# A change to a kernel

A Trainium2 kernel in raw Bass. Each change is traced through the code before it is run; then its result is given, and at the end why.

## The inputs

From the reference program:

~~~python
D_MODEL = 1024
BATCH = 1
SEQ = 1024
DEPTH = 2
N_MIXERS = 3
EPS = 1e-6
D_FF = 4 * D_MODEL
MLSTM_HEADS = 4
MLSTM_DV = D_MODEL // MLSTM_HEADS
MLSTM_DQK = MLSTM_DV // 2
MLSTM_CHUNK = 128
GATE_SOFTCAP = 15.0
MLSTM_QK = MLSTM_HEADS * MLSTM_DQK
MLSTM_IN = 2 * MLSTM_QK + 2 * D_MODEL + 2 * MLSTM_HEADS
DIFF_HEADS = 8
DIFF_DH = D_MODEL // (2 * DIFF_HEADS)
DIFF_DV = 2 * DIFF_DH
Q_BLOCK = 128
ROPE_THETA = 10000.0
SSD_INNER = 2 * D_MODEL
SSD_HEADDIM = 64
SSD_HEADS = SSD_INNER // SSD_HEADDIM
SSD_GROUPS = 8
SSD_STATE = 128
SSD_CONV = 4
SSD_CHUNK = 128
SSD_BC = SSD_GROUPS * SSD_STATE
SSD_CONV_DIM = SSD_INNER + 2 * SSD_BC
SSD_IN = SSD_INNER + SSD_CONV_DIM + SSD_HEADS
kernel_name = 'hybrid_mlstm_diffattn_ssd_trunk'
~~~

The reference program's inputs, by name, type and shape:

~~~text
x: float32 [1, 1024, 1024]
ln_mix: float32 [2, 1024]
ln_mlp: float32 [2, 1024]
w_up: float32 [2, 1024, 4096]
w_down: float32 [2, 4096, 1024]
ln_f: float32 [1024]
mlstm_w_in: float32 [1, 1024, 3080]
mlstm_b_gate: float32 [1, 8]
mlstm_norm: float32 [1, 1024]
mlstm_w_out: float32 [1, 1024, 1024]
diff_w_in: float32 [1, 1024, 3072]
diff_lam: float32 [1, 4, 64]
diff_norm: float32 [1, 128]
diff_w_out: float32 [1, 1024, 1024]
ssd_w_in: float32 [0, 1024, 6176]
ssd_conv_w: float32 [0, 4, 4096]
ssd_conv_b: float32 [0, 4096]
ssd_dt_bias: float32 [0, 32]
ssd_A_log: float32 [0, 32]
ssd_D: float32 [0, 32]
ssd_norm: float32 [0, 2048]
ssd_w_out: float32 [0, 2048, 1024]
~~~

## The kernel

This version passes the check below. Parts that the changes do not touch are left out, as marked.

~~~python
import math
import concourse.bass as bass
from concourse import mybir
from contextlib import ExitStack
import numpy as np
D = 1024
S = 1024
P = 128
NT = D // P
HALF = S // 2
NB = S // P
DFF = 4 * D
MH = 4
MV = D // MH
MQ = MV // 2
AH = 8
EPS = 1e-6
CAP = 15.0
NEG = -1e30
# ... lines 20 to 25 stand in the diff
    inv = (np.float32(10000.0) ** (-np.arange(0, dh, 2, dtype=np.float32) / np.float32(dh))).astype(np.float32)
    ang = np.arange(S, dtype=np.float32)[None, :] * inv[:, None]
    c, s = np.cos(ang), np.sin(ang)
    return (np.concatenate([c, c, c, c], 0).astype(np.float32),
            np.concatenate([-s, s, -s, s], 0).astype(np.float32))
class Chain:
    def __init__(self, engine, sem):
        self.engine, self.sem, self.base, self.n = engine, sem, 0, 0
    def link(self, ins):
        ins.then_inc(self.sem, 1)
        self.n += 1
        self.engine.wait_ge(self.sem, self.base + self.n)
    def turn(self, start, index, per):
        self.base, self.n = start + index * per, 0
    def straight(self, start):
        self.base, self.n = start, 0
class Feed:
    def __init__(self, do, total):
        self.do, self.total, self.at = do, total, 0
    def __call__(self, n):
        end = min(self.at + n, self.total)
        self.do(self.at, end)
# ... lines 48 to 54 stand in the diff
    G_MIX = [1, 1 + 24 + 8 + 64]
    G_OUT = [g + 24 for g in G_MIX]
    G_MLP = [g + 8 for g in G_OUT]
    HID_OUT = [0, 80]
    HID_MLP = [16, 96]
    hspill = nc.dram_tensor("hspill", [P, NT, S], f32, kind="Internal").ap()
    with ExitStack() as ctx:
        def sem(name):
            return ctx.enter_context(nc.semaphore(name))
        def sb(name, shape, dt=f32, stack=ctx):
            return stack.enter_context(nc.sbuf_tensor(name, shape, dt))
        h = sb("h", [P, NT, S])
        rstd_bc = sb("rstd_bc", [P, 2, HALF])
        acc = sb("acc", [P, 2, HALF])
        relu = sb("relu", [P, 2, HALF])
        sq = sb("sq", [P, 2, HALF])
# ... lines 71 to 74 left out
        gain = sb("gain", [P, 5, NT])
# ... lines 76 to 78 left out
        small = sb("small", [P, 12, NB])
        rstd = sb("rstd", [P, NB])
# ... lines 81 to 87 stand in the diff
        w_lo = sb("w_lo", [P, 2, NT, P], f32r)
        with ExitStack() as s:
            fin = sb("fin", [P, NT, S], stack=s)
            fout = sb("fout", [P, NT, D], stack=s)
        act_hi = sb("act_hi", [P, NT, S], f32r)
        act_lo = sb("act_lo", [P, NT, S], f32r)
        with ExitStack() as s:
            x_tok = sb("x_tok", [P, NB, D], stack=s)
        with ExitStack() as s:
            m_next = sb("m_next", [P, 4, S], stack=s)
            m_cur = sb("m_cur", [P, 4, S], stack=s)
            mo = sb("mo", [P, 2, S], stack=s)
# ... lines 100 to 103 left out
            cb = sb("cb", [P, 8, P], stack=s)
        with ExitStack() as s:
            a_next = sb("a_next", [P, 3, S], stack=s)
            swap = sb("swap", [P, S], stack=s)
# ... lines 108 to 115 stand in the diff
            at = sb("at", [P, NB, P], stack=s)
        hid_hi = sb("hid_hi", [P, NT, S], f32r)
        hid_lo = sb("hid_lo", [P, NT, S], f32r)
# ... lines 119 to 132 left out
        o8 = sq[:, :, :].rearrange("p a b -> p (a b)").rearrange("p (n d) -> p n d", d=P)
        dps = ctx.enter_context(nc.psum_tensor("dps", [P, 2, HALF], f32))
        aps = ctx.enter_context(nc.psum_tensor("aps", [P, 4, HALF], f32))
# ... lines 136 to 142 stand in the diff
        half_done = sem("half_done")
        evac = sem("evac")
        act_ready = sem("act_ready")
        emit_hi = sem("emit_hi")
# ... lines 147 to 154 stand in the diff
        lam_sums, lam_exp = sem("lam_sums"), sem("lam_exp")
        gate_act, gate_dve = sem("gate_act"), sem("gate_dve")
        gt_done, gates_ready = sem("gt_done"), sem("gates_ready")
        rowsel_ready, rb_done, nm_ready = sem("rowsel_ready"), sem("rb_done"), sem("nm_ready")
# ... lines 159 to 165 stand in the diff
        vt_done, vt_ready = sem("vt_done"), sem("vt_ready")
# ... lines 167 to 173 stand in the diff
        @block.sync
        def _(sp):
            def load_panel(g, slot, src):
                sp.wait_ge(w_split, g - 1)
                sp.dma_start(w_raw[:, slot], src).then_inc(w_ld[slot], 16)
# ... lines 179 to 186 stand in the diff
            for j in range(2):
                sp.dma_start(w_raw[:, 0, :, 32 * j:32 * j + MH],
                             m_w[:, gcol0 + MH * j:gcol0 + MH * (j + 1)]
                             .rearrange("(t p) n -> p t n", p=P)).then_inc(gate_ld, 16)
            def mixer_loads(layer):
                def six(i, first=False):
                    g = G_MIX[layer] + 6 * i
                    for p in range(6):
                        if layer == 0:
                            w = m_w
                            base, step = [(1024, 256), (1152, 256), (512, 128), (0, 128),
# ... lines 198 to 204 left out
                        slot = (G_MIX[layer] + p) % 2
                        if first and layer == 0 and p == 0:
                            sp.dma_start(w_raw[:, slot], tiles(w, col)).then_inc(w_ld[slot], 16)
                        else:
                            load_panel(g + p, slot, tiles(w, col))
                        if first and p == 1:
                            sp.wait_ge(act_ready, 32 * layer + 16)
                            sp.dma_start(hspill, h[:, :, :]).then_inc(spilled, 16)
                six(0, True)
                with sp.Fori(1, 4) as i:
                    six(i)
                w = (m_w_out if layer == 0 else a_w_out)[0]
                for p in range(2):
# ... lines 218 to 224 stand in the diff
                        load_panel(G_OUT[layer] + 2 * i + p, (G_OUT[layer] + p) % 2,
                                   tiles(w, i * (2 * P) + p * P))
            def mlp_loads(layer):
                g0 = G_MLP[layer]
# ... lines 229 to 243 left out
            for n in range(NB):
                sp.wait_ge(f_out, 2 * n + 2)
                sp.dma_start(out_v[:, n], fout[:, n]).then_inc(out_st, 16)
            sp.wait_ge(out_st, 16 * NB)
# ... lines 248 to 253 stand in the diff
            nc.gpsimd.memset(ones[:, :], 1.0).then_inc(pool_chain, 1)
            pool.wait_ge(pool_chain, 4)
            nc.gpsimd.affine_select(out=ident[:, :], in_=ident[:, :], compare_op=ALU.not_equal,
                                    fill=1.0, base=0, pattern=[[-1, P]],
# ... lines 258 to 264 left out
            def split(g, slot, use, first=False):
                if not first:
                    pool.wait_ge(w_ld[slot], 16 * use)
                    pool.wait_ge(half_done, 2 * (g - 1))
                nc.gpsimd.tensor_tensor(w_hi[:, slot], w_raw[:, slot],
                                        ones[:, :].unsqueeze(1).broadcast_to([P, NT, P]),
                                        ALU.mult).then_inc(pool_chain, 1)
                pool.wait_ge(pool_chain, 5 + g)
                nc.gpsimd.tensor_tensor(w_lo[:, slot], w_raw[:, slot], w_hi[:, slot].bitcast(f32),
                                        ALU.subtract).then_inc(w_split, 1)
            pool.wait_ge(gate_ld, 32)
# ... lines 276 to 295 stand in the diff
                    last = nc.tensor.matmul(dps[:, half], w_hi[:, slot, k], rl, start=False,
                                            stop=(k == NT - 1))
                    if hook and k == 3:
                        hook()
                last.then_inc(half_done, 1)
            def dense(g0, slot0, start, end):
                for u in range(start, end):
                    p, half, k = u // 16, (u // 8) % 2, u % 8
                    g, slot = g0 + p, (slot0 + p) % 2
# ... lines 305 to 309 left out
                    nc.tensor.matmul(dps[:, half], w_hi[:, slot, k], rh, start=(k == 0), stop=False)
                    nc.tensor.matmul(dps[:, half], w_lo[:, slot, k], rh, start=False, stop=False)
                    last = nc.tensor.matmul(dps[:, half], w_hi[:, slot, k], rl, start=False, stop=(k == NT - 1))
                    if k == NT - 1:
# ... lines 314 to 319 stand in the diff
                last.then_inc(ss_done, 1)
            def broadcast_rstd(e):
                pe.wait_ge(rstd_ready, e + 1)
# ... lines 323 to 327 left out
            def first_panel(g, e, first=False):
                half_panel(g, g % 2, 0, act_hi, act_lo, act_ready, 16 * e, first=first)
# ... lines 330 to 340 stand in the diff
                A, H = (act_hi, act_lo), (hid_hi, hid_lo)
                first_panel(g0, e)
                panels(g0, s0, 2, *A, skip=1)
# ... lines 344 to 350 left out
                with pe.Fori(0, 3) as c:
                    down(c)
                    with pe.Fori(0, 4) as i:
                        panels(g0 + 16 * (c + 1) + 2 * i, s0, 2, *A)
# ... lines 355 to 361 stand in the diff
            for d in range(NT):
# ... lines 363 to 371 stand in the diff
            first_panel(G_GATE, 0, first=True)
            def gate_transposes():
# ... lines 374 to 378 left out
            def mlstm_core(hd, feed):
# ... lines 380 to 416 left out
                pe.wait_ge(hy_ready, hd + 1)
# ... lines 418 to 431 left out
            def attention_core(hd, a, feed):
                if a:
                    pe.wait_ge(oy_out, 2 * hd)
                pe.wait_ge(evac, 2 * (G_MIX[1] + 3 * hd + 3))
                for n in range(NB):
                    last = nc.tensor.transpose(mps[:, n // 4, (n % 4) * P:(n % 4 + 1) * P],
                                               a_next[:, 2, n * P:(n + 1) * P], ident[:, :])
# ... lines 439 to 444 stand in the diff
                        w = max(P * (m + 1), 2 * P)
                        for c in range(2):
                            if m >= 1:
                                pe.wait_ge(exp_done, 2 * (n - 1) + c + 1)
                            rows_ = slice(m * P, (m + 1) * P)
# ... lines 450 to 458 stand in the diff
                        m, n = s - 1, 8 * hd + s - 1
                        pe.wait_ge(comb_ready, n + 1)
# ... lines 461 to 479 left out
                pe.wait_ge(on_ready, hd + 1)
# ... lines 481 to 486 left out
            def two_heads(i, last=False):
                for a in range(2):
                    more = 0 if last and a else 3 * 16
                    g, slot = G_MIX[1] + 6 * i + 3 * (a + 1), (G_MIX[1] + 3 * (a + 1)) % 2
# ... lines 491 to 508 left out
        def _(act):
            for e, src in enumerate([ln_mix[0], ln_mlp[0], ln_mix[1], ln_mlp[1], ln_f]):
                act.dma_start(gain[:, e], src.rearrange("(t p) -> p t", p=P), allow_slow_non_contiguous=True).then_inc(const_ld, 16)
# ... lines 512 to 514 left out
            for j in range(2):
                act.dma_start(gbias[32 * j:32 * j + MH, 0:1],
                              m_b[0, MH * j:MH * (j + 1)].rearrange("(p t) -> p t", t=1)).then_inc(const_ld, 16)
            act.dma_start(lam[:, :, :], a_lam[0].partition_broadcast(P)).then_inc(const_ld, 16)
            act.wait_ge(const_ld, 16 * 10)
# ... lines 520 to 546 stand in the diff
                for d in range(NT):
                    for half in range(2):
                        emit(e, d, half, 16 * e + 2 * d + half,
                             evac, 2 * (g + d) + half + 1)
            def mlp(layer):
                g0 = G_MLP[layer]
                def up(c, f, u):
                    for half in range(2):
                        n = 64 * layer + 16 * c + 2 * f + half
                        act.wait_ge(evac, 2 * (g0 + 16 * c + f) + half + 1)
                        act.wait_ge(hid_ready, HID_MLP[layer] + 16 * c + 2 * f + half - 1)
# ... lines 558 to 564 stand in the diff
                            up(c, 2 * i + p, p)
                emissions(2 * layer + 2, g0 + 56)
            act.wait_ge(lam_sums, 1)
            nc.scalar.activation(lamc[:, 0:2], lamc[:, 2:4], ACT.Exp).then_inc(lam_exp, 1)
# ... lines 569 to 575 stand in the diff
                                         bias=gbias[32:32 + MH, 1:2]))
            ch.link(nc.scalar.activation(g_ex, g_tf, ACT.Exp, scale=-CAP))
            nc.scalar.activation(g_nlf, g_ex, ACT.Ln, bias=1.0)
            nc.scalar.activation(g_li, g_ti, ACT.Copy, scale=CAP).then_inc(gate_act, 1)
            act.wait_ge(gate_dve, 1)
            nc.scalar.activation(g_out[32:32 + MH], g_afloor, ACT.Exp)
            nc.scalar.activation(g_out[64:64 + MH], g_akey, ACT.Exp)
# ... lines 583 to 589 stand in the diff
                nc.scalar.activation(mo[:, :, :], mo[:, :, :], ACT.Sigmoid).then_inc(sig_ready, 1)
                act.wait_ge(nm_ready, hd + 1)
                for s in range(NB + 1):
                    if s < NB:
# ... lines 594 to 598 left out
                        nc.scalar.activation(vt[:, b, 0:MV], aps[:, b, P:3 * P], ACT.Copy).then_inc(v_ready, 1)
# ... lines 600 to 603 left out
                    if s >= 1:
                        c, n, b = s - 1, 8 * hd + s - 1, (s - 1) % 2
                        act.wait_ge(n_done, n + 1)
# ... lines 607 to 625 stand in the diff
                    for q, r in enumerate([32, 0, 96, 64]):
                        act.dma_start(to[32 * q:32 * q + 32], a_next[r:r + 32, j]).then_inc(swapped[j], 16)
                act.wait_ge(vt_done, hd + 1)
                for j in range(2):
                    last = nc.scalar.activation(vtok[:, 4 * j:4 * j + 4],
                                                mps[:, j].rearrange("p (n d) -> p n d", d=P), ACT.Copy)
# ... lines 632 to 641 stand in the diff
                        for t in range(BATCHES[m]):
                            u = BEFORE[m] + t
# ... lines 644 to 647 left out
                            nc.scalar.activation(at[:, 3 * t:3 * t + k],
                                                 mps[:, u % 2, 0:k * P].rearrange("p (n d) -> p n d", d=P),
                                                 ACT.Copy).then_inc(t_out, 1)
                    if s < NB:
                        m, n = s, 8 * hd + s
                        w = P * (m + 1)
                        for c in range(2):
# ... lines 655 to 657 left out
                            nc.scalar.activation(ee[:, c, 0:w], flat(aps[:, 2 * c:2 * c + 2])[:, 0:w],
                                                 ACT.Exp, bias=small[:, 7 + c, m:m + 1],
                                                 accum_out=small[:, 9 + c, m:m + 1]).then_inc(exp_done, 1)
                    if s >= 1:
# ... lines 662 to 664 left out
                        nc.scalar.activation(o8[:, m], mps[:, 0, 3 * P:4 * P], ACT.Copy,
                                             scale=small[:, 11, m:m + 1])
# ... lines 667 to 689 stand in the diff
                                    AX.X, ALU.add).then_inc(lam_sums, 1)
            nc.vector.tensor_scalar(gbias[0:4, 1:2], gbias[0:4, 0:1], 1.0 / CAP, None, ALU.mult)
            nc.vector.tensor_scalar(gbias[32:36, 1:2], gbias[32:36, 0:1], 1.0 / CAP, None, ALU.mult)
            ch.link(nc.vector.tensor_scalar(again[:, 1:2], again[:, 0:1], 1.0 - LAM_INIT, None, ALU.mult))
            dve.wait_ge(lam_exp, 1)
            ch.link(nc.vector.tensor_tensor(lamc[:, 2:3], lamc[:, 1:2], lamc[:, 0:1], ALU.subtract))
            ch.link(nc.vector.tensor_scalar(lamc[:, 0:1], lamc[:, 2:3], -LAM_INIT, None, ALU.add))
            dve.wait_ge(const_ok, 4)
# ... lines 698 to 703 stand in the diff
                else:
# ... lines 705 to 721 stand in the diff
                    ch.link(nc.vector.tensor_copy(rstd_bc[:, 1], aps[:, 1]))
            def take(g, half, dst, scale=1.0):
                dve.wait_ge(half_done, 2 * g + half + 1)
                nc.vector.scalar_tensor_tensor(dst, dps[:, half], scale, rstd_bc[:, half], ALU.mult,
                                               ALU.mult).then_inc(evac, 1)
            def add_h(g, d, half):
                cut = slice(half * HALF, (half + 1) * HALF)
                dve.wait_ge(half_done, 2 * g + half + 1)
                nc.vector.tensor_tensor(h[:, d, cut], h[:, d, cut], dps[:, half:half + 1] if
# ... lines 731 to 739 stand in the diff
                                                hid_hi[:, t, cut].bitcast(f32),
                                                ALU.subtract).then_inc(hid_ready, 1)
            def out_product(layer):
                nc.vector.memset(acc[:, :, :], 0.0)
                for d in range(NT):
                    dve.wait_ge(reloaded, 16 * (8 * layer + NT))
# ... lines 746 to 748 left out
            def mlp(layer):
                g0 = G_MLP[layer]
                def up(c, f):
                    for half in range(2):
                        g = g0 + 16 * c + f
                        cut = slice(half * HALF, (half + 1) * HALF)
                        dve.wait_ge(half_done, 2 * g + half + 1)
                        nc.vector.scalar_tensor_tensor(relu[:, half], dps[:, half], 0.0, rstd_bc[:, half],
                                                       ALU.max, ALU.mult).then_inc(evac, 1)
                        dve.wait_ge(sq_ready, 64 * layer + 16 * c + 2 * f + half + 1)
                        nc.vector.tensor_tensor(hid_lo[:, ds(f, 1), cut], sq[:, half:half + 1],
                                                hid_hi[:, ds(f, 1), cut].bitcast(f32),
                                                ALU.subtract).then_inc(hid_ready, 1)
# ... lines 762 to 779 left out
            for d in range(NT):
                dve.wait_ge(xt_done, d + 1)
                for half in range(2):
                    nc.vector.tensor_copy(h[:, d, half * HALF:(half + 1) * HALF],
                                          aps[:, 2 * (d % 2) + half]).then_inc(xt_copied, 1)
# ... lines 785 to 790 stand in the diff
                                        rstd_bc[0:32 + MH, half], ALU.mult).then_inc(evac, 1)
            nc.vector.memset(g_out, 0.0)
# ... lines 793 to 798 stand in the diff
                last = nc.vector.tensor_tensor_scan(out=g_nb[:, chunk[c]], data0=g_nlf[:, chunk[c]],
                                                    data1=g_nlf[:, chunk[c]], initial=0.0,
                                                    op0=ALU.add, op1=ALU.max)
# ... lines 802 to 808 stand in the diff
                end = slice((c + 1) * P - 1, (c + 1) * P)
                ch.link(nc.vector.tensor_tensor(mst[:, c + 1:c + 2], g_m[:, end], g_nb[:, end], ALU.subtract))
                nc.vector.tensor_scalar(g_astate[:, chunk[c]], g_m[:, chunk[c]], mst[:, c:c + 1], None,
                                        ALU.subtract)
# ... lines 813 to 826 stand in the diff
                                             [:, :, 32 * q:32 * q + MH])
            ch.link(last)
            nc.vector.memset(small[:, 0, 0:1], 0.0).then_inc(gates_ready, 1)
            def mlstm_core(hd, feed):
                dve.wait_ge(evac, 2 * (G_MIX[0] + 6 * hd + 4))
                nc.vector.tensor_scalar(flat(rowsel[:, :, :]), rows, ident[:, ds(hd, 1)], None,
                                        ALU.mult).then_inc(rowsel_ready, 1)
                nc.vector.tensor_scalar(selrow, rows, ident[:, ds(hd + 32, 1)], None,
                                        ALU.mult).then_inc(rowsel_ready, 1)
# ... lines 836 to 848 left out
                for s in range(NB + 1):
                    if s < NB:
# ... lines 851 to 856 left out
                        nc.vector.tensor_tensor(pm[:, b], em[:, b], aps[:, b, 3 * P:4 * P],
                                                ALU.mult).then_inc(p_ready, 1)
                        feed(3)
                    if s >= 1:
                        c, n, b = s - 1, 8 * hd + s - 1, (s - 1) % 2
                        dve.wait_ge(n_done, n + 1)
                        nc.vector.scalar_tensor_tensor(st[:, 1 - b], st[:, b],
                                                       sc[:, c // 4, (c % 4 + 1) * P - 1:(c % 4 + 1) * P],
                                                       mps[:, 0, 0:MV + 1], ALU.mult,
                                                       ALU.add).then_inc(st_ready, 1)
                        feed(2 if s < NB else 6)
                dve.wait_ge(num_out, 8 * hd + 8)
                den = hn[:, :, MV]
                ch.link(nc.vector.scalar_tensor_tensor(small[:, 7], den, -1.0, den, ALU.mult, ALU.max))
                ch.link(nc.vector.tensor_tensor(small[:, 7], small[:, 7],
                                                cols[:, 1, :, ds(hd, 1)].rearrange("p a b -> p (a b)"), ALU.max))
# ... lines 873 to 882 stand in the diff
                                        ALU.mult).then_inc(hy_ready, 1)
# ... lines 884 to 886 left out
                for j in range(2):
                    for half in range(2):
                        cut = slice(half * HALF, (half + 1) * HALF)
                        nc.vector.scalar_tensor_tensor(h[:, ds(2 * hd + j, 1), cut].rearrange("p a b -> p (a b)"),
# ... lines 891 to 897 stand in the diff
                ch.turn(start, hd, PER_HEAD)
                feed = Feed(lambda u, v: mlstm_takes(hd + 1, u, v), 6 * 16)
                mlstm_core(hd, feed)
                assert ch.n == PER_HEAD
# ... lines 902 to 914 left out
            def attention_core(hd, feed):
                dve.wait_ge(evac, 2 * (G_MIX[1] + 3 * hd + 2))
                for j, (to, partner) in enumerate([(rot[:, :], swap[:, :]), (ee[:, 0], ee[:, 1])]):
                    nc.vector.tensor_tensor(to, a_next[:, j], cosb[:, :], ALU.mult)
                    dve.wait_ge(swapped[j], 64 * hd + 64)
# ... lines 920 to 933 stand in the diff
                        w = P * (m + 1)
# ... lines 935 to 943 left out
                        ch.link(nc.vector.tensor_scalar(small[:, 1, m:m + 1], small[:, 0, m:m + 1],
                                                        small[:, 9, m:m + 1], lamc[:, 0:1], ALU.mult, ALU.mult))
                        nc.vector.scalar_tensor_tensor(ee[:, 0, 0:w], ee[:, 1, 0:w], small[:, 1, m:m + 1],
                                                       ee[:, 0, 0:w], ALU.mult, ALU.add).then_inc(comb_ready, 1)
# ... lines 948 to 957 stand in the diff
                dve.wait_ge(spilled, 32)
                for half in range(2):
                    nc.vector.tensor_scalar(flat(h[:, ds(hd, 1), half * HALF:(half + 1) * HALF]),
# ... lines 961 to 967 stand in the diff
                feed = Feed(lambda u, v: attention_takes(hd + 1, u, v), 3 * 16)
                attention_core(hd, feed)
                assert ch.n == PER_HEAD
# ... lines 971 to 977 left out
            dve.wait_ge(rstd_ready, 5)
            for n in range(NB):
                for j in range(2):
                    dve.wait_ge(ft_done, 2 * n + j + 1)
                    nc.vector.tensor_scalar(fout[:, n, j * HALF:(j + 1) * HALF], aps[:, 2 * (n % 2) + j],
                                            rstd[:, n:n + 1], None, ALU.mult).then_inc(f_out, 1)
# ... lines 984 to 998 left out
~~~

## The check

Each version is built for the chip and then run in the instruction-level simulator with its race detector on. The run must end, and the outputs must be finite and agree with the reference within bounds. A version can fail by a data race, a semaphore race, a deadlock, NaN or inf, wrong values, a read of memory that it has not written, or a refusal by the build. The simulator fills memory that was never written with NaN and refuses most reads of bytes that still belong to an earlier tile.

## Change 1, to the kernel above

~~~diff
--- before.py
+++ after.py
@@ -20,6 +20,8 @@
 BATCHES = [-(-(m + 1) // 3) for m in range(NB)]
 BEFORE = [sum(BATCHES[:m]) for m in range(NB)]
 BATCH = sum(BATCHES)
+RSQRT_LINKS = 9
+MAP = [slice(0, 64), slice(64, 128)]
 LAM_INIT = 0.8 - 0.6 * math.exp(-0.3 * 1)
 def rope_constants():
     dh = D // (2 * AH)
@@ -48,7 +50,7 @@
         self.at = end
 def trunk(nc, x, ln_mix, ln_mlp, w_up, w_down, ln_f, m_w_in, m_b, m_norm, m_w_out,
           a_w_in, a_lam, a_norm, a_w_out, cos_t, sin_t, out):
-    f32, f32r = mybir.dt.float32, mybir.dt.float32r
+    f32, f32r, i32 = mybir.dt.float32, mybir.dt.float32r, mybir.dt.int32
     ALU, ACT, AX = mybir.AluOpType, mybir.ActivationFunctionType, mybir.AxisListType
     ds = bass.ds
     G_GATE = 0
@@ -81,7 +83,6 @@
         cols = sb("cols", [P, 3, NB, MH])
         lam = sb("lam", [P, 4, 64])
         lamc = sb("lamc", [P, 4])
-        mapm = sb("mapm", [P, 2])
         mst = sb("mst", [MH, NB + 1])
         w_raw = sb("w_raw", [P, 2, NT, P])
         w_hi = sb("w_hi", [P, 2, NT, P], f32r)
@@ -108,8 +109,7 @@
             rot = sb("rot", [P, S], stack=s)
             q_hi = sb("q_hi", [P, 2, S], f32r, stack=s)
             q_lo = sb("q_lo", [P, 2, S], f32r, stack=s)
-            k_hi = sb("k_hi", [P, S], f32r, stack=s)
-            k_lo = sb("k_lo", [P, S], f32r, stack=s)
+            k_st = sb("k_st", [P, 2, S], f32r, stack=s)
             cosb = sb("cosb", [P, S], stack=s)
             sinb = sb("sinb", [P, S], stack=s)
             ee = sb("ee", [P, 2, S], stack=s)
@@ -136,7 +136,7 @@
         mps = ctx.enter_context(nc.psum_tensor("mps", [P, 2, HALF], f32))
         const_ld, cs_ld = sem("const_ld"), sem("cs_ld")
         gate_ld = sem("gate_ld")
-        x_ld = sem("x_ld")
+        x_ld = [sem(f"x_ld{d}") for d in range(NT)]
         w_ld = [sem("w_ld0"), sem("w_ld1")]
         w_split = sem("w_split")
         const_ok = sem("const_ok")
@@ -147,8 +147,8 @@
         hid_ready = sem("hid_ready")
         sq_ready = sem("sq_ready")
         ysplit = sem("ysplit")
-        xt_done, xt_copied = sem("xt_done"), sem("xt_copied")
-        ss_done, ms_ready, rs_ready = sem("ss_done"), sem("ms_ready"), sem("rs_ready")
+        xt_done, xt_copied, x_added = sem("xt_done"), sem("xt_copied"), sem("x_added")
+        ss_done = sem("ss_done")
         rstd_ready, bc_done = sem("rstd_ready"), sem("bc_done")
         spilled, reloaded = sem("spilled"), sem("reloaded")
         dve_chain, act_chain, pool_chain = sem("dve_chain"), sem("act_chain"), sem("pool_chain")
@@ -159,7 +159,7 @@
         sig_ready = sem("sig_ready")
         a_done, v_ready, e_ready, p_ready = sem("a_done"), sem("v_ready"), sem("e_ready"), sem("p_ready")
         n_done, st_ready, num_out = sem("n_done"), sem("st_ready"), sem("num_out")
-        hms_ready, hrs_ready, hy_ready = sem("hms_ready"), sem("hrs_ready"), sem("hy_ready")
+        hy_ready = sem("hy_ready")
         hy_done, y_out = sem("hy_done"), sem("y_out")
         swapped = [sem("q_swapped"), sem("k_swapped")]
         rot_ready, qk_hi, qk_ready = sem("rot_ready"), sem("qk_hi"), sem("qk_ready")
@@ -167,7 +167,7 @@
         s_done, max_ready, exp_done = sem("s_done"), sem("max_ready"), sem("exp_done")
         comb_ready, t_done, t_out = sem("comb_ready"), sem("t_done"), sem("t_out")
         pv_done, o_out = sem("pv_done"), sem("o_out")
-        oms_ready, ors_ready, on_ready = sem("oms_ready"), sem("ors_ready"), sem("on_ready")
+        on_ready = sem("on_ready")
         oy_done, oy_out = sem("oy_done"), sem("oy_out")
         ft_done, f_out, out_st = sem("ft_done"), sem("f_out"), sem("out_st")
         block = ctx.enter_context(nc.Block())
@@ -179,8 +179,9 @@
             def tiles(w, col):
                 return w[:, ds(col, P)].rearrange("(t p) n -> p t n", p=P)
             x_v = x[0].rearrange("(n p) d -> p n d", p=P)
-            for n in range(NB):
-                sp.dma_start(x_tok[:, n], x_v[:, n]).then_inc(x_ld, 16)
+            for d in range(NT):
+                sp.dma_start(x_tok[:, :, d * P:(d + 1) * P],
+                             x_v[:, :, d * P:(d + 1) * P]).then_inc(x_ld[d], 16)
             gcol0 = 2 * MH * MQ + 2 * D
             m_w, a_w = m_w_in[0], a_w_in[0]
             sp.wait_ge(const_ok, 1)
@@ -218,7 +219,7 @@
                     g = G_OUT[layer] + p
                     load_panel(g, g % 2, tiles(w, p * P))
                 for t in range(NT):
-                    sp.wait_ge(hid_ready, HID_OUT[layer] + 2 * t + 2)
+                    sp.wait_ge(hid_ready, HID_OUT[layer] + NT + t + 1)
                     sp.dma_start(h[:, t], hspill[:, t]).then_inc(reloaded, 16)
                 with sp.Fori(1, 4) as i:
                     for p in range(2):
@@ -248,6 +249,7 @@
         @block.gpsimd
         def _(pool):
             nc.gpsimd.memset(w_raw[:, 0], 0.0).then_inc(const_ok, 1)
+            nc.gpsimd.memset(acc[:, :, :], 0.0)
             nc.gpsimd.memset(ident[:, :], 0.0).then_inc(pool_chain, 1)
             nc.gpsimd.memset(mask_sl[:, :], 0.0).then_inc(pool_chain, 1)
             nc.gpsimd.memset(mask_qk[:, :], 0.0).then_inc(pool_chain, 1)
@@ -276,20 +278,25 @@
             split(0, 0, 0, first=True)
             pool.wait_ge(w_ld[1], 16)
             split(1, 1, 0, first=True)
+            for n in range(2 * NT):
+                pool.wait_ge(emit_hi, n + 1)
+                if n >= 2:
+                    pool.wait_ge(x_added, n - 1)
+                nc.gpsimd.tensor_tensor(acc[:, n % 2], acc[:, n % 2], sq[:, n % 2], ALU.add).then_inc(x_added, 1)
             split(2, 0, 1)
             with pool.Fori(0, (G_MLP[1] + 64 - 3) // 2) as i:
                 split(3 + 2 * i, 1, i + 2)
                 split(4 + 2 * i, 0, i + 2)
         @block.tensor
         def _(pe):
-            def half_panel(g, slot, half, hi, lo, ready=None, base=0, hook=None, first=False):
+            def half_panel(g, slot, half, hi, lo, ready=None, base=0, hook=None, first=False, by_half=False):
                 if half == 0:
                     pe.wait_ge(w_split, g + 1)
                 if not first:
                     pe.wait_ge(evac, 2 * g + half - 1)
                 for k in range(NT):
                     if ready is not None:
-                        pe.wait_ge(ready, base + 2 * k + half + 1)
+                        pe.wait_ge(ready, base + (NT * half + k if by_half else 2 * k + half) + 1)
                     rh, rl = hi[:, k, half * HALF:(half + 1) * HALF], lo[:, k, half * HALF:(half + 1) * HALF]
                     nc.tensor.matmul(dps[:, half], w_hi[:, slot, k], rh, start=(k == 0), stop=False)
                     nc.tensor.matmul(dps[:, half], w_lo[:, slot, k], rh, start=False, stop=False)
@@ -314,6 +321,8 @@
                         last.then_inc(half_done, 1)
             def sum_squares(e):
                 pe.wait_ge(act_ready, 16 * (e + 1))
+                if e == 0:
+                    pe.wait_ge(x_added, 16)
                 for j in range(NB):
                     last = nc.tensor.matmul(mps[:, 0, j:j + 1], acc[:, j // 4, (j % 4) * P:(j % 4 + 1) * P],
                                             ones[:, 0:1], start=True, stop=True)
@@ -330,11 +339,11 @@
                 sum_squares(e)
                 half_panel(g, g % 2, 1, act_hi, act_lo, act_ready, 16 * e,
                            hook=lambda: broadcast_rstd(e), first=first)
-            def panels(g, slot0, n, hi, lo, ready=None, base=0, skip=0):
+            def panels(g, slot0, n, hi, lo, ready=None, base=0, skip=0, by_half=False):
                 for p in range(skip, n):
                     for half in range(2):
                         half_panel(g + p, (slot0 + p) % 2, half, hi, lo,
-                                   ready if p == 0 else None, base)
+                                   ready if p == 0 else None, base, by_half=by_half)
             def mlp(layer):
                 g0, e = G_MLP[layer], 2 * layer + 1
                 s0 = g0 % 2
@@ -355,7 +364,7 @@
                 down(3)
             def out_product(layer):
                 g = G_OUT[layer]
-                panels(g, g % 2, 2, hid_hi, hid_lo, ready=hid_ready, base=HID_OUT[layer])
+                panels(g, g % 2, 2, hid_hi, hid_lo, ready=hid_ready, base=HID_OUT[layer], by_half=True)
                 with pe.Fori(1, 4) as i:
                     panels(g + 2 * i, g % 2, 2, hid_hi, hid_lo)
             pe.wait_ge(const_ok, 4)
@@ -363,9 +372,8 @@
                 b = 2 * (d % 2)
                 if d >= 2:
                     pe.wait_ge(xt_copied, 2 * (d - 1))
+                pe.wait_ge(x_ld[d], 16)
                 for n in range(NB):
-                    if d == 0:
-                        pe.wait_ge(x_ld, 16 * NB)
                     last = nc.tensor.transpose(aps[:, b + n // 4, (n % 4) * P:(n % 4 + 1) * P],
                                                x_tok[:, n, d * P:(d + 1) * P], ident[:, :])
                 last.then_inc(xt_done, 1)
@@ -439,6 +447,7 @@
                 last.then_inc(vt_done, 1)
                 feed(16)
                 pe.wait_ge(qk_ready, hd + 1)
+                pe.wait_ge(qk_hi, 6 * hd + 6)
                 for s in range(NB + 1):
                     if s < NB:
                         m, n = s, 8 * hd + s
@@ -450,9 +459,8 @@
                             for o in range(0, w, HALF):
                                 e = max(min(w, o + HALF), o + 2 * P)
                                 to = aps[:, 2 * c + o // HALF, 0:e - o]
-                                nc.tensor.matmul(to, q_hi[:, c, rows_], k_hi[:, o:e], start=True, stop=False)
-                                nc.tensor.matmul(to, q_lo[:, c, rows_], k_hi[:, o:e], start=False, stop=False)
-                                last = nc.tensor.matmul(to, q_hi[:, c, rows_], k_lo[:, o:e],
+                                nc.tensor.matmul(to, q_hi[:, c, rows_], k_st[:, c, o:e], start=True, stop=False)
+                                last = nc.tensor.matmul(to, q_lo[:, c, rows_], k_st[:, c, o:e],
                                                         start=False, stop=True)
                             last.then_inc(s_done, 1)
                     if s >= 1:
@@ -520,27 +528,21 @@
             def emit(e, d, half, n, ready, value):
                 cut = slice(half * HALF, (half + 1) * HALF)
                 act.wait_ge(ready, value)
-                if not isinstance(n, int) or n >= 2:
-                    act.wait_ge(act_ready, n - 1)
+                if n >= 2:
+                    act.wait_ge(x_added if e == 0 else act_ready, n - 1)
                 src = h[:, d, cut]
                 nc.scalar.activation(sq[:, half], src, ACT.Square)
                 to = fin if e == 4 else act_hi
                 nc.scalar.activation(to[:, d, cut], src, ACT.Copy,
                                      scale=gain[:, e, d:d + 1]).then_inc(emit_hi, 1)
-            def rsqrt(ready, value, ms, ln, out_, done, chain):
-                act.wait_ge(ready, value)
-                chain.link(nc.scalar.activation(ln, ms, ACT.Ln))
-                nc.scalar.activation(out_, ln, ACT.Exp, scale=-0.5).then_inc(done, 1)
             ch = Chain(act, act_chain)
-            def norm(e):
-                rsqrt(ms_ready, e + 1, small[:, 0], small[:, 1], small[:, 2], rs_ready, ch)
             def split_y(layer):
                 if layer == 0:
                     act.wait_ge(y_out, 4 * MH)
                 else:
                     act.wait_ge(oy_out, 2 * AH)
-                for t in range(NT):
-                    for half in range(2):
+                for half in range(2):
+                    for t in range(NT):
                         cut = slice(half * HALF, (half + 1) * HALF)
                         nc.scalar.activation(hid_hi[:, t, cut], h[:, t, cut], ACT.Copy).then_inc(ysplit, 1)
             def emissions(e, g):
@@ -558,7 +560,6 @@
                         cut = slice(half * HALF, (half + 1) * HALF)
                         nc.scalar.activation(hid_hi[:, ds(f, 1), cut], relu[:, half:half + 1], ACT.Square)
                         nc.scalar.activation(sq[:, half], relu[:, half], ACT.Square).then_inc(sq_ready, 1)
-                norm(2 * layer + 1)
                 with act.Fori(0, 4) as c:
                     with act.Fori(0, 4) as i:
                         for p in range(2):
@@ -569,7 +570,6 @@
             for d in range(NT):
                 for half in range(2):
                     emit(0, d, half, 2 * d + half, xt_copied, 2 * d + half + 1)
-            norm(0)
             act.wait_ge(evac, 2)
             ch.link(nc.scalar.activation(g_ti, g_z[0:MH], ACT.Tanh, scale=1.0 / CAP, bias=gbias[0:MH, 1:2]))
             ch.link(nc.scalar.activation(g_tf, g_z[32:32 + MH], ACT.Tanh, scale=1.0 / CAP,
@@ -583,7 +583,6 @@
             nc.scalar.activation(rows[32:32 + MH], g_astate, ACT.Exp, scale=-1.0)
             nc.scalar.activation(rows[0:MH], g_m, ACT.Copy, scale=-1.0).then_inc(gate_act, 1)
             act.wait_ge(gates_ready, 1)
-            MCH = ch.n
             def mlstm_core(hd):
                 g = G_MIX[0] + 6 * hd
                 act.wait_ge(evac, 2 * (g + 6))
@@ -607,19 +606,14 @@
                         nc.scalar.activation(hn[:, c], aps[:, 2 + b, 0:MV + 1], ACT.Copy)
                         nc.scalar.activation(mps[:, 1, b * MV:(b + 1) * MV], aps[:, 2 + b, 0:MV], ACT.Square,
                                              accum_out=small[:, 3, c:c + 1]).then_inc(num_out, 1)
-                rsqrt(hms_ready, hd + 1, small[:, 4], small[:, 5], small[:, 6], hrs_ready, ch)
             with act.Fori(0, MH) as hd:
-                ch.turn(MCH, hd, 1)
                 mlstm_core(hd)
-            ch.straight(MCH + MH)
             split_y(0)
             emissions(1, G_OUT[0])
             mlp(0)
             act.wait_ge(half_done, 2 * G_MIX[1])
             act.dma_start(cosb[:, :], cos_t).then_inc(cs_ld, 16)
             act.dma_start(sinb[:, :], sin_t).then_inc(cs_ld, 16)
-            norm(2)
-            ACH = ch.base + ch.n
             def attention_core(hd):
                 for j, to in enumerate([swap[:, :], ee[:, 1]]):
                     act.wait_ge(evac, 2 * (G_MIX[1] + 3 * hd + j + 1))
@@ -632,10 +626,12 @@
                 last.then_inc(vt_ready, 1)
                 act.wait_ge(rot_ready, 2 * hd + 1)
                 for c in range(2):
-                    last = nc.scalar.activation(q_hi[:, c], rot[:, :], ACT.Copy, scale=mapm[:, c:c + 1])
-                last.then_inc(qk_hi, 1)
+                    nc.scalar.activation(q_hi[MAP[c], c], rot[MAP[c], :], ACT.Copy).then_inc(qk_hi, 1)
                 act.wait_ge(rot_ready, 2 * hd + 2)
-                nc.scalar.activation(k_hi[:, :], ee[:, 0], ACT.Copy).then_inc(qk_hi, 1)
+                for c in range(2):
+                    nc.scalar.activation(k_st[MAP[c], c], ee[MAP[c], 0], ACT.Copy).then_inc(qk_hi, 1)
+                for c in range(2):
+                    nc.scalar.activation(q_hi[MAP[1 - c], c], rot[MAP[c], :], ACT.Copy).then_inc(qk_hi, 1)
                 for s in range(NB + 1):
                     if s >= 1:
                         m, n = s - 1, 8 * hd + s - 1
@@ -667,23 +663,15 @@
                         nc.scalar.activation(acc[:, b, 0:P], mps[:, 0, 3 * P:4 * P], ACT.Square,
                                              scale=small[:, 11, m:m + 1],
                                              accum_out=small[:, 3, m:m + 1]).then_inc(o_out, 1)
-                rsqrt(oms_ready, hd + 1, small[:, 4], small[:, 5], small[:, 6], ors_ready, ch)
             with act.Fori(0, AH) as hd:
-                ch.turn(ACH, hd, 1)
                 attention_core(hd)
-            ch.straight(ACH + AH)
             split_y(1)
             emissions(3, G_OUT[1])
             mlp(1)
-            norm(4)
         @block.vector
         def _(dve):
             dve.wait_ge(const_ld, 16 * 10)
             ch = Chain(dve, dve_chain)
-            nc.vector.memset(acc[:, :, :], 0.0)
-            for c in range(2):
-                nc.vector.memset(mapm[64 * c:64 * c + 64, c:c + 1], 1.0)
-                nc.vector.memset(mapm[64 - 64 * c:128 - 64 * c, c:c + 1], 0.0)
             ch.link(nc.vector.tensor_tensor(relu[:, 0, 0:64], lam[:, 0], lam[:, 1], ALU.mult))
             ch.link(nc.vector.tensor_tensor(relu[:, 0, 64:128], lam[:, 2], lam[:, 3], ALU.mult))
             nc.vector.tensor_reduce(lamc[:, 2:4], relu[:, 0, 0:128].rearrange("p (a b) -> p a b", a=2),
@@ -698,6 +686,11 @@
             def emit(e, d, half, n):
                 cut = slice(half * HALF, (half + 1) * HALF)
                 dve.wait_ge(emit_hi, n + 1)
+                if e == 0:
+                    nc.vector.scalar_tensor_tensor(act_lo[:, d, cut], h[:, d, cut], gain[:, e, d:d + 1],
+                                                   act_hi[:, d, cut].bitcast(f32), ALU.mult,
+                                                   ALU.subtract).then_inc(act_ready, 1)
+                    return
                 add = nc.vector.tensor_tensor(acc[:, half], acc[:, half], sq[:, half], ALU.add)
                 if e == 4:
                     add.then_inc(act_ready, 1)
@@ -705,17 +698,20 @@
                     nc.vector.scalar_tensor_tensor(act_lo[:, d, cut], h[:, d, cut], gain[:, e, d:d + 1],
                                                    act_hi[:, d, cut].bitcast(f32), ALU.mult,
                                                    ALU.subtract).then_inc(act_ready, 1)
-            def newton(y, xx, out_, t):
-                ch.link(nc.vector.tensor_tensor(t, y, y, ALU.mult))
-                ch.link(nc.vector.tensor_tensor(t, t, xx, ALU.mult))
-                ch.link(nc.vector.tensor_scalar(t, t, -0.5, 1.5, ALU.mult, ALU.add))
-                return nc.vector.tensor_tensor(out_, y, t, ALU.mult)
+            def rsqrt(v, y, t):
+                ch.link(nc.vector.tensor_scalar(y.bitcast(i32), v.bitcast(i32), -0.5, float(0x5F3759DF),
+                                                ALU.mult, ALU.add))
+                for step in range(3):
+                    ch.link(nc.vector.tensor_tensor(t, y, y, ALU.mult))
+                    ch.link(nc.vector.scalar_tensor_tensor(t, t, -0.5, v, ALU.mult, ALU.mult))
+                    last = nc.vector.scalar_tensor_tensor(y, t, 1.5, y, ALU.add, ALU.mult)
+                    if step < 2:
+                        ch.link(last)
+                return last
             def norm(e):
                 dve.wait_ge(ss_done, e + 1)
-                nc.vector.tensor_scalar(small[:, 0], mps[:, 0, 0:NB], 1.0 / D, EPS, ALU.mult,
-                                        ALU.add).then_inc(ms_ready, 1)
-                dve.wait_ge(rs_ready, e + 1)
-                newton(small[:, 2], small[:, 0], rstd[:, :], small[:, 1]).then_inc(rstd_ready, 1)
+                ch.link(nc.vector.tensor_scalar(small[:, 0], mps[:, 0, 0:NB], 1.0 / D, EPS, ALU.mult, ALU.add))
+                rsqrt(small[:, 0], rstd[:, :], small[:, 1]).then_inc(rstd_ready, 1)
                 if e < 4:
                     dve.wait_ge(bc_done, e + 1)
                     nc.vector.tensor_copy(rstd_bc[:, 0], aps[:, 0])
@@ -731,9 +727,9 @@
                                         isinstance(d, bass.DynSlice) else dps[:, half],
                                         ALU.add).then_inc(evac, 1)
             def split_y(layer):
-                for t in range(NT):
-                    for half in range(2):
-                        n = 2 * t + half
+                for half in range(2):
+                    for t in range(NT):
+                        n = NT * half + t
                         cut = slice(half * HALF, (half + 1) * HALF)
                         dve.wait_ge(ysplit, 16 * layer + n + 1)
                         nc.vector.tensor_tensor(hid_lo[:, t, cut], h[:, t, cut],
@@ -785,6 +781,13 @@
                 for half in range(2):
                     emit(0, d, half, 2 * d + half)
             norm(0)
+            def mlstm_takes(hd, start, end):
+                dsts = [(m_next[:, 0], 1.0), (m_next[:, 1], 1.0), (m_next[:, 2], 1.0),
+                        (m_next[:, 3], MQ ** -0.5), (mo[:, 0], 1.0), (mo[:, 1], 1.0)]
+                for u in range(start, end):
+                    if u % 8 == 7:
+                        (dst, scale), half = dsts[u // 16], (u // 8) % 2
+                        take(G_MIX[0] + 6 * hd + u // 16, half, dst[:, half * HALF:(half + 1) * HALF], scale)
             for half in range(2):
                 dve.wait_ge(half_done, half + 1)
                 nc.vector.tensor_tensor(g_z[0:32 + MH, half * HALF:(half + 1) * HALF], dps[0:32 + MH, half],
@@ -793,6 +796,7 @@
             nc.vector.memset(rows, 0.0)
             nc.vector.memset(vt[:, :, MV:MV + 1], 1.0)
             nc.vector.memset(mst[:, 0:1], 0.0)
+            mlstm_takes(0, 0, 16)
             dve.wait_ge(gate_act, 1)
             chunk = [slice(c * P, (c + 1) * P) for c in range(NB)]
             for c in range(NB):
@@ -802,7 +806,10 @@
             ch.link(last)
             g_g = g_out[0:MH]
             ch.link(nc.vector.tensor_tensor(g_g, g_li, g_nb, ALU.add))
+            mlstm_takes(0, 16, 24)
             for c in range(NB):
+                if c in (3, 6):
+                    mlstm_takes(0, 8 * (c // 3 + 2), 8 * (c // 3 + 3))
                 ch.link(nc.vector.tensor_tensor_scan(out=g_m[:, chunk[c]], data0=g_g[:, chunk[c]],
                                                      data1=g_g[:, chunk[c]], initial=mst[:, c:c + 1],
                                                      op0=ALU.max, op1=ALU.max))
@@ -813,14 +820,7 @@
                 nc.vector.tensor_scalar(g_akey[:, chunk[c]], g_g[:, chunk[c]], g_m[:, end], None,
                                         ALU.subtract)
             nc.vector.tensor_tensor(g_afloor, g_nb, g_m, ALU.subtract).then_inc(gate_dve, 1)
-            def mlstm_takes(hd, start, end):
-                dsts = [(m_next[:, 0], 1.0), (m_next[:, 1], 1.0), (m_next[:, 2], 1.0),
-                        (m_next[:, 3], MQ ** -0.5), (mo[:, 0], 1.0), (mo[:, 1], 1.0)]
-                for u in range(start, end):
-                    if u % 8 == 7:
-                        (dst, scale), half = dsts[u // 16], (u // 8) % 2
-                        take(G_MIX[0] + 6 * hd + u // 16, half, dst[:, half * HALF:(half + 1) * HALF], scale)
-            mlstm_takes(0, 0, 6 * 16)
+            mlstm_takes(0, 5 * 8, 6 * 16)
             dve.wait_ge(gt_done, 1)
             for q in range(3):
                 last = nc.vector.tensor_copy(cols[:, q], aps[:, 0:2].rearrange("p a (c r) -> p (a c) r", r=P)
@@ -873,10 +873,8 @@
                 ch.link(nc.vector.reciprocal(small[:, 8], small[:, 7]))
                 ch.link(nc.vector.tensor_tensor(small[:, 9], small[:, 8], small[:, 8], ALU.mult))
                 ch.link(nc.vector.tensor_tensor(small[:, 9], small[:, 9], small[:, 3], ALU.mult))
-                nc.vector.tensor_scalar(small[:, 4], small[:, 9], 1.0 / MV, EPS, ALU.mult,
-                                        ALU.add).then_inc(hms_ready, 1)
-                dve.wait_ge(hrs_ready, hd + 1)
-                ch.link(newton(small[:, 6], small[:, 4], small[:, 10], small[:, 5]))
+                ch.link(nc.vector.tensor_scalar(small[:, 4], small[:, 9], 1.0 / MV, EPS, ALU.mult, ALU.add))
+                ch.link(rsqrt(small[:, 4], small[:, 10], small[:, 5]))
                 ch.link(nc.vector.tensor_tensor(small[:, 10], small[:, 10], small[:, 8], ALU.mult))
                 nc.vector.tensor_tensor(hn[:, :, 0:MV], hn[:, :, 0:MV],
                                         small[:, 10].unsqueeze(2).broadcast_to([P, NB, MV]),
@@ -891,7 +889,7 @@
                                                        aps[:, 2 * j + half], mgain[:, ds(2 * hd + j, 1)],
                                                        mo[:, j, cut], ALU.mult, ALU.mult).then_inc(y_out, 1)
                 dve.wait_ge(y_out, 4 * hd + 4)
-            PER_HEAD = 11
+            PER_HEAD = 9 + RSQRT_LINKS
             dve.wait_ge(gate_act, 2)
             start = ch.base + ch.n
             with dve.Fori(0, MH - 1) as hd:
@@ -920,14 +918,17 @@
                     ch.link(nc.vector.tensor_tensor(partner, partner, sinb[:, :], ALU.mult))
                     nc.vector.tensor_tensor(to, to, partner, ALU.add).then_inc(rot_ready, 1)
                 feed(8)
-                dve.wait_ge(qk_hi, 2 * hd + 1)
                 for c in range(2):
-                    nc.vector.scalar_tensor_tensor(q_lo[:, c], rot[:, :], mapm[:, c:c + 1],
-                                                   q_hi[:, c].bitcast(f32), ALU.mult, ALU.subtract)
-                dve.wait_ge(qk_hi, 2 * hd + 2)
-                nc.vector.tensor_tensor(k_lo[:, :], ee[:, 0], k_hi[:, :].bitcast(f32),
-                                        ALU.subtract).then_inc(qk_ready, 1)
+                    dve.wait_ge(qk_hi, 6 * hd + c + 1)
+                    for to in (MAP[c], MAP[1 - c]):
+                        nc.vector.tensor_tensor(q_lo[to, c], rot[MAP[c], :], q_hi[MAP[c], c].bitcast(f32),
+                                                ALU.subtract)
                 feed(8)
+                for c in range(2):
+                    dve.wait_ge(qk_hi, 6 * hd + c + 3)
+                    last = nc.vector.tensor_tensor(k_st[MAP[1 - c], c], ee[MAP[c], 0],
+                                                   k_st[MAP[c], c].bitcast(f32), ALU.subtract)
+                last.then_inc(qk_ready, 1)
                 for s in range(NB + 1):
                     if s < NB:
                         m, n = s, 8 * hd + s
@@ -948,10 +949,9 @@
                     if s >= 1:
                         feed(3 if s < NB else 10)
                 dve.wait_ge(o_out, 8 * hd + 8)
-                nc.vector.tensor_scalar(small[:, 4], small[:, 3], 1.0 / (D // AH), EPS, ALU.mult,
-                                        ALU.add).then_inc(oms_ready, 1)
-                dve.wait_ge(ors_ready, hd + 1)
-                ch.link(newton(small[:, 6], small[:, 4], small[:, 2], small[:, 5]))
+                ch.link(nc.vector.tensor_scalar(small[:, 4], small[:, 3], 1.0 / (D // AH), EPS, ALU.mult,
+                                                ALU.add))
+                ch.link(rsqrt(small[:, 4], small[:, 2], small[:, 5]))
                 nc.vector.tensor_tensor(o8, o8, small[:, 2].unsqueeze(2).broadcast_to([P, NB, P]),
                                         ALU.mult).then_inc(on_ready, 1)
                 dve.wait_ge(oy_done, hd + 1)
@@ -961,7 +961,7 @@
                                             mps[:, half], again[:, 1:2], None, ALU.mult).then_inc(oy_out, 1)
             dve.wait_ge(cs_ld, 32)
             attention_takes(0, 0, 3 * 16)
-            PER_HEAD = 2 + 4 * NB + 4
+            PER_HEAD = 4 + 4 * NB + RSQRT_LINKS
             start = ch.base + ch.n
             with dve.Fori(0, AH - 1) as hd:
                 ch.turn(start, hd, PER_HEAD)
~~~

### Trace

1. Hunks in order:
- Constants `RSQRT_LINKS = 9` and `MAP`; dtype `i32`.
- `mapm` removed. `k_hi`/`k_lo` become `k_st [P, 2, S]`, the same bytes.
- `x_ld` becomes eight semaphores; `x_added` is added; the ms/rs, hms/hrs and oms/ors semaphores go.
- SP: x is loaded by column block; the h reload waits on `NT + t + 1`.
- Pool: memsets `acc` and makes 16 adds of `sq` into `acc`.
- PE: `by_half`, an `x_added` wait, `x_ld[d]`, scores in two matmuls, a `qk_hi` wait.
- ACT: `x_added` wait in `emit`, `rsqrt`/`norm` removed, `split_y` half-outer, six `qk_hi` increments per head.
- DVE: e = 0 emission without `acc`, bit-trick `rsqrt`, `split_y` order, takes moved among the gates, new q/k split, new PER_HEAD values.

2. x loads. DMA d fills `x_tok[:, :, d*P:(d+1)*P]` with 512-byte runs. PE waits `x_ld[d] >= 16` and transposes that column block for all n. Each DMA has its own semaphore, so 16 means all of its data has landed. The transpose of d reads no other block.

3. Pool adds. Is `acc` zero before add 0? The `acc` memset has no increment, but the ident memset follows it in the strict FIFO queue, and `pool.wait_ge(pool_chain, 4)` needs all four later increments. Both instructions also give each Q7 core its own partitions. Add n uses `acc[:, n % 2]`, last written by add n-2, whose increment makes `x_added` n-1; the wait is exactly that. At n = 15 the wait is 14, so add 13 is done.

4. The other side of `sq`: ACT emission n rewrites `sq[:, n % 2]` after `x_added >= n - 1`, meaning add n-2 has read it. For n = 2 the value is 1, for n = 15 it is 14. Pool reads after `emit_hi >= n + 1`, and the Square precedes the incrementing Copy on ACT. PE reads `acc` only after `x_added >= 16`. DVE's later memset of `acc` in `out_product` follows `ss_done`, so it is ordered. At e = 1, n = 16 ACT falls back to `act_ready >= 15`, and the last Pool read lies behind PE, `ss_done` and the evacuations.

5. Can Pool's place in the queue deadlock? Before the adds it needs `gate_ld` 32 and `w_ld[1]` 16. SP issues both after `const_ok >= 1`, and the first mixer load carries no split wait. ACT emissions need `xt_copied`, which comes from PE and DVE. `split(2)` comes after the adds and needs `half_done` 2, i.e. all of panel 0; PE produces that once `x_added` reaches 16. No cycle.

6. `split_y`. ACT and DVE both run half 0 for t = 0..7, then half 1; counts n+1 are 1..8 and 9..16. PE with `by_half` waits base + 8*half + k + 1: 1 for (0,0), 8 for (0,7), 9 for (1,0), 16 for (1,7). SP overwrites `h[:, t]` after 8 + t + 1, when DVE has finished both halves of t; DVE's wait on `ysplit` puts ACT's reads first too. Right for base 0 and base 80.

7. `rsqrt` arithmetic. The bits of v are read as int32, times -0.5, plus 0x5F3759DF (about 1.597e9). The skill page on VectorE says integers are exact only below 2^24, so the guess loses low bits, roughly 64 units against a guess error of some 3 percent. The result is positive and below 2^31. Each step is t = y*y, t = -0.5*t*v, y = (t+1.5)*y, Newton's formula. Three steps take 3e-2 to about 2e-3, 5e-6, then fp32 rounding. EPS keeps v above zero.

8. Chain links. Inside: 1 + 3*2 + 2 = 9 = `RSQRT_LINKS`. Attention: 2 rotation links, 4*NB, 1 for `small[:, 4]`, 9, 1 outer = 4 + 4*NB + 9. The mLSTM head replaces newton's 3+1 by 1+9+1, so 11 becomes 18 = 9 + 9. Every read of y or t follows a link. The last y is linked, or signalled as `rstd_ready`.

9. Waits that left ACT. At an mLSTM head's end ACT no longer waits on `hms_ready`. Its next head starts with `evac >= 2*(g + 6)`, the last `mo` take, and the last head is followed by `y_out`. In attention, next-head evacuations can come early, so may the DMA overwrite `ee[:, 1]` while DVE combines it? DVE's combine increments `comb_ready`, PE waits on it for the transposes, and ACT's square and `o_out` for m = 7 follow that PE work. `swap` was last read before `rot_ready`. `small[:, 3]` is rewritten after the next `rot_ready`, behind DVE's read. After the last head `oy_out` covers ACT. The mlp and first attention head wait on `evac`, which lies behind DVE's norm.

10. Score operands. ACT writes `q_hi[MAP[c], c]` and `k_st[MAP[c], c]` with the high parts, then copies high q to the other half. DVE writes q_lo to both halves and low k into `k_st[MAP[1 - c], c]`. For c = 0, rows 0-63 give qhi·khi and rows 64-127 qhi·klo; the q_lo matmul adds qlo·khi and qlo·klo. The sum is the full product, and all 128 partitions of each operand are written.

11. Ordering there. Increments per head: 1, 2 q; 3, 4 k; 5, 6 copied q. DVE waits 6hd+1, +2 for q and +3, +4 for k. PE waits `qk_ready` and 6hd+6. ACT's third loop writes `q_hi[MAP[1-c], c]` while DVE reads `q_hi[MAP[c], c]`: disjoint partitions. DVE's two inputs start at the same partition (0 or 64), so the VectorE page's quadrant hang does not apply. `rot` is rewritten only after DVE has waited for `o_out`, behind ACT's copies. PE's `feed(16)` precedes its `qk_ready` wait, so DVE's later increment after two `feed(8)` calls blocks nothing.

12. Moved takes. Ranges 0-16, 16-24, 24-32 (c = 3), 32-40 (c = 6), 40-96 cover each u once. Could DVE now await a panel that PE makes only after `gate_transposes`? Before the change all takes already preceded the `gt_done` wait, but the PE call order is left out. Whether `g_z`, `g_li` or `g_nb` overlap `m_next` is also left out. No printed line shows either fault.

13. The riskiest new access is the Pool/ACT exchange over `sq` and `acc`, closed by `x_added` n-1 on both engines; next come the stacked halves, closed by the per-c `qk_hi` counts. The moved takes leave some doubt. The forecast is a pass.

Verdict before the run: it passes the check (chance of passing: 84 in 100).

### Result

The version passed the check.

## Why change 1 passed

A near version failed with a semaphore race:

~~~text
SemaphoreRace: PE (I-593) waits for semaphore $103 x_ld0 >= 16, which can be met by SP (I-52) (incremented it to 16) and also by SP (I-56) (incremented it to 32): on hardware the wait may pass after either.
~~~

From that version to this one:

~~~diff
--- before.py
+++ after.py
@@ -137,5 +137,5 @@
         const_ld, cs_ld = sem("const_ld"), sem("cs_ld")
         gate_ld = sem("gate_ld")
-        x_ld = [sem(f"x_ld{j}") for j in range(4)]
+        x_ld = [sem(f"x_ld{d}") for d in range(NT)]
         w_ld = [sem("w_ld0"), sem("w_ld1")]
         w_split = sem("w_split")
@@ -182,5 +182,5 @@
             for d in range(NT):
                 sp.dma_start(x_tok[:, :, d * P:(d + 1) * P],
-                             x_v[:, :, d * P:(d + 1) * P]).then_inc(x_ld[d % 4], 16)
+                             x_v[:, :, d * P:(d + 1) * P]).then_inc(x_ld[d], 16)
             gcol0 = 2 * MH * MQ + 2 * D
             m_w, a_w = m_w_in[0], a_w_in[0]
@@ -373,5 +373,5 @@
                 if d >= 2:
                     pe.wait_ge(xt_copied, 2 * (d - 1))
-                pe.wait_ge(x_ld[d % 4], 16 * (d // 4 + 1))
+                pe.wait_ge(x_ld[d], 16)
                 for n in range(NB):
                     last = nc.tensor.transpose(aps[:, b + n // 4, (n % 4) * P:(n % 4 + 1) * P],
~~~

The easiest place to break was the split x load. SP issues eight DMAs back to back, with no wait between them, and PE waits before each transpose group. The passing version gives every DMA its own counter: `.then_inc(x_ld[d], 16)` with `pe.wait_ge(x_ld[d], 16)`. Each counter has one source, so 16 can only mean that column block d has landed.

The near version used four counters, `x_ld[d % 4]`, with the wait `16 * (d // 4 + 1)`. Blocks 0 and 4 both raised `x_ld0`. The message names this: PE's wait for 16 can be met by I-52, which takes it to 16, and also by I-56, which takes it to 32. The DMA page explains the danger: a DMA's 16 arrives in parts from engines that finish independently, so increments of block 4 can fill the count while part of block 0 is still missing. PE could then transpose stale bytes of `x_tok`. That outcome on a chip was not run.

The DMA page advises one semaphore per in-flight slot; the deciding rule is that a partial wait must not be one that either of two DMAs in flight can meet, and the message reports its breach. The old kernel also let eight DMAs share `x_ld`, but PE waited for the full `16 * NB` before the first transpose, a value that needs every increment.

The trace in hindsight. Step 2 decided it: each DMA has its own semaphore, "so 16 means all of its data has landed". That is the property the near version lacked. Step 13 named the `sq`/`acc` exchange as the riskiest place rather than these counters, yet step 2 had closed them. The link counts recount to 9, 18 and 4 + 4*NB + 9, and the moved takes cover 0 to 96 once.

Step 9 leans on left-out lines for the order between `comb_ready`, PE's last product and ACT's `o_out`. Step 12 left open the panel order on PE and the overlap of gate tiles with `m_next`. The pass settles both for the simulator; it shows nothing about the chip.

To carry over. When one load is split into several DMAs issued without waits between them, check that each partial wait has a semaphore raised by one DMA only; a shared one is sound only when every increment that the wait does not count is ordered after the wait or after the increments that it counts.
